# A change to a kernel

A Trainium2 kernel in raw Bass. Each change is traced through the code before it is run; then its result is given, and at the end why.

## The inputs

From the reference program:

~~~python
D_MODEL = 2048
BATCH = 1
SEQ = 256
DEPTH = 1
CHUNK = 64
N_MIXERS = 3
HEAD_DIM = 64
ROPE_THETA = 10000.0
MAX_START_FRAME = 4096
RMS_EPS = 1e-6
SUBLN_EPS = 1e-5
MASK_VALUE = -1e30
SWA_WINDOW = 128
SWA_WINDOW_CHUNKS = SWA_WINDOW // CHUNK
SWA_Q_HEADS = D_MODEL // HEAD_DIM
SWA_KV_HEADS = 8
SWA_GROUP = SWA_Q_HEADS // SWA_KV_HEADS
DIFF_HEADS = D_MODEL // (2 * HEAD_DIM)
DIFF_Q_BLOCK = 128
RWKV_HEAD = 64
RWKV_HEADS = D_MODEL // RWKV_HEAD
RWKV_DECAY_LORA = 96
RWKV_AAA_LORA = 96
RWKV_GATE_LORA = 256
RWKV_LNX_EPS = 64e-5
FFN_HIDDEN = ((8 * D_MODEL // 3 + 255) // 256) * 256
N_SWA_LAYERS = (DEPTH + N_MIXERS - 1) // N_MIXERS
N_DIFF_LAYERS = (DEPTH + N_MIXERS - 2) // N_MIXERS
N_RWKV_LAYERS = DEPTH // N_MIXERS
kernel_name = "hybrid_swa_diff_rwkv7_adaln_sandwich"
~~~

The reference program's inputs, by name, type and shape:

~~~text
x: float32 [1, 256, 2048]
c: float32 [1, 2048]
positions: int32 [1, 256]
mod_w: float32 [1, 2048, 12288]
mod_b: float32 [1, 12288]
norm_g: float32 [1, 4, 2048]
ffn_w_in: float32 [1, 2048, 11264]
ffn_w_out: float32 [1, 5632, 2048]
swa_w_qkv: float32 [1, 2048, 3072]
swa_w_o: float32 [1, 2048, 2048]
swa_sinks: float32 [1, 32]
diff_w_qkv: float32 [0, 2048, 6144]
diff_w_o: float32 [0, 2048, 2048]
diff_lambda: float32 [0, 4, 64]
diff_subln_g: float32 [0, 128]
rwkv_mu: float32 [0, 6, 2048]
rwkv_w_rkv: float32 [0, 3, 2048, 2048]
rwkv_w_o: float32 [0, 2048, 2048]
rwkv_w0: float32 [0, 2048]
rwkv_w1: float32 [0, 2048, 96]
rwkv_w2: float32 [0, 96, 2048]
rwkv_a0: float32 [0, 2048]
rwkv_a1: float32 [0, 2048, 96]
rwkv_a2: float32 [0, 96, 2048]
rwkv_g1: float32 [0, 2048, 256]
rwkv_g2: float32 [0, 256, 2048]
rwkv_k_k: float32 [0, 2048]
rwkv_k_a: float32 [0, 2048]
rwkv_r_k: float32 [0, 32, 64]
rwkv_lnx_g: float32 [0, 2048]
rwkv_lnx_b: float32 [0, 2048]
~~~

## The kernel

This version passes the check below. Parts that the changes do not touch are left out, as marked.

~~~python
from contextlib import ExitStack
import concourse.bass as bass
from concourse import mybir
P = 128
F32 = mybir.dt.float32
F32R = mybir.dt.float32r
I32 = mybir.dt.int32
ACT = mybir.ActivationFunctionType
ALU = mybir.AluOpType
AX = mybir.AxisListType
D = 2048
T = 256
HB = T // P
KT = D // P
N = 512
NB = D // N
HD = 64
HALF = HD // 2
CHUNK = 64
QH = D // HD
# ... lines 21 to 23 left out
FB = F // N
# ... lines 25 to 30 left out
MHALF = D // 2
# ... lines 32 to 38 left out
PI_IN = 3.1415925
TWO_PI = (6.28125, 0.0019350051879882812, 3.0199188e-07)
# ... lines 41 to 47 stand in the diff
        def sem(name):
            return ctx.enter_context(nc.semaphore(name))
# ... lines 50 to 56 left out
        cb = sb("cb", [P, D])
# ... lines 58 to 66 left out
        ones = sb("ones", [P, P])
        gcol = sb("gcol", [P, 4, KT])
        mbias = sb("mbias", [P, 6 * KT])
        modT = sb("modT", [P, 6 * KT])
        acol = sb("acol", [P, KT])
        vcol = sb("vcol", [P, KT])
# ... lines 73 to 86 left out
        def at(name, kb, shape, dt=F32):
            return nc.alloc_sbuf_tensor_at(name, shape, dt, offset=base + int(kb * 1024))
# ... lines 89 to 92 left out
        freq = at("freq", 73.5, [P, HALF])
        ccol = at("ccol", 64, [P, KT])
        ccz = at("ccz", 78, [P, KT, 32])
        gacc = at("gacc", 67, [P, 2, N])
        graw = [at(f"graw{s}", 8 * s, [P, GP * N])[:, :] for s in range(GRING)]
        oThi = at("oThi", 0, [P, KT, T], F32R)
        oTlo = at("oTlo", 16, [P, KT, T], F32R)
        qs = at("qs", 32, [P, HB, N])
        qs0 = at("qs0", 70, [P, HB, N])
        q1a, q1b, q1c = (at(f"q1{e}", kb, [P, HB, N]) for e, kb in (("a", 74), ("b", 32), ("c", 36)))
        qr = at("qr", 36, [P, HB, N])
# ... lines 104 to 109 stand in the diff
        vS = at("vS", 60, [P, KVW])
        pS = at("pS", 62, [P, 2, 2, 4, P])
        pT = at("pT", 70, [P, 2, 2, N])
        whi_g = at("whi_g", 0, [P, WP, N], F32R)
        wlo_g = at("wlo_g", 16, [P, WP, N], F32R)
        whi_in = at("whi_in", 0, [P, 2, WP, N], F32R)
        wlo_in = at("wlo_in", 16, [P, 2, WP, N], F32R)
# ... lines 117 to 123 stand in the diff
        guT = at("guT", 0, [P, FT, T])
        diag3 = at("diag3", 44, [P, 8, P])
        sg = at("sg", 72, [P, HB, N])
        gu = at("gu", 76, [P, HB, N])
        ps = ctx.enter_context(nc.psum_tensor("ps", [P, 8, N], F32))
# ... lines 129 to 131 left out
        w_loaded = [sem(f"w_loaded{s}") for s in range(WRING)]
        hi_done, lo_half, lo_done = sem("hi_done"), sem("lo_half"), sem("lo_done")
        pe_done = sem("pe_done")
        m_loaded = [sem(f"m_loaded{s}") for s in range(MRING)]
        g_loaded = [sem(f"g_loaded{s}") for s in range(GRING)]
        gate_loaded = [sem(f"gate_loaded{s}") for s in range(2)]
        late_loaded = [sem(f"late_loaded{s}") for s in range(4)]
        acc_step = sem("acc_step")
        cz_zero, g_step, g_evac, reduced, mod_added = (
            sem(n) for n in ("cz_zero", "g_step", "g_evac", "reduced", "mod_added"))
        cb_in, g_in, gain_in, cb_pe = sem("cb_in"), sem("g_in"), sem("gain_in"), sem("cb_pe")
        c_in, k_in, x_in, x1_in = sem("c_in"), sem("k_in"), sem("x_in"), sem("x1_in")
        consts = sem("consts")
        id_zero, id_done = sem("id_zero"), sem("id_done")
        silu_c = sem("silu_c")
        setup = sem("setup")
        sines = sem("sines")
        tables = sem("tables")
        xsq, xms, xrs, xn, xt, nT_done = (sem(n) for n in ("xsq", "xms", "xrs", "xn", "xt", "nT_done"))
        a1, hf_done, hhi_done, h_ready = (sem(n) for n in ("a1", "hf_done", "hhi_done", "h_ready"))
        half_done, half_evac = sem("half_done"), sem("half_evac")
        q1_pe, q1_evac, q1_add, q1_sum = sem("q1_pe"), sem("q1_evac"), sem("q1_add"), sem("q1_sum")
        rope_a, rope_b, rope_c = sem("rope_a"), sem("rope_b"), sem("rope_c")
        zeros, v_shift = sem("zeros"), sem("v_shift")
        qk_pe, qT_done, kT_done = sem("qk_pe"), sem("qT_done"), sem("kT_done")
        sc_pe, rmax, m_ready, es_sum, es_done = (
            sem(n) for n in ("sc_pe", "rmax", "m_ready", "es_sum", "es_done"))
        p_exp, den_sum, r_ready, p_act = (
# ... lines 160 to 165 stand in the diff
        hf2, hhi2, h2_ready, a2 = (sem(n) for n in ("hf2", "hhi2", "h2_ready", "a2"))
        nq_done, f3_done, h3_hi, h3_ready = sem("nq_done"), sem("f3_done"), sem("h3_hi"), sem("h3_ready")
        f_half, silu_done, gu_done, gu_pe, guT_done = (
            sem(n) for n in ("f_half", "silu_done", "gu_done", "gu_pe", "guT_done"))
        gk_hi, gk_lo = sem("gk_hi"), sem("gk_lo")
        y2_bank, y2sq, y2sum, y2ms, y2rs, y2_step, y2_gated, y2_diag, y2_pe, y2_act, stored = (
            sem(n) for n in ("y2_bank", "y2sq", "y2sum", "y2ms", "y2rs", "y2_step", "y2_gated", "y2_diag", "y2_pe", "y2_act", "stored"))
# ... lines 173 to 176 left out
        def split_of(q, s):
# ... lines 178 to 180 left out
            if g in (36, 37):
                e = slice(8 * (g - 36), 8 * (g - 35))
                return [t[:, e].rearrange("p (w a) t -> p w (a t)", w=WP) for t in (hThi, hTlo)]
            if g == 40:
                return whi_m, wlo_m
# ... lines 186 to 191 stand in the diff
        @block.sync
        def _(sp):
            def load_w(q, s, src, first=False):
# ... lines 195 to 197 left out
                sp.dma_start(raw[:, s], src).then_inc(w_loaded[s], 16)
            def load_g(n, j):
# ... lines 200 to 202 left out
                sp.dma_start(graw[p % GRING], mod_h[n, j]).then_inc(g_loaded[p % GRING], 16)
            def load_m(n, j):
# ... lines 205 to 207 left out
                src = mod_w[bass.ds(4 * (n - 4 if isinstance(n, int) and n < 8 else n - 8) + f, 1), :,
                            half * MHALF:(half + 1) * MHALF]
                sp.dma_start(mraw[:, j % 4], src.rearrange("a p k -> p (a k)")).then_inc(m_loaded[j % 4], 16)
            def block_src(w, r, col):
                return w[bass.ds(col, 1), r].rearrange("a p t n -> p (a t) n")
            sp.dma_start(ccol[:, :], cT).then_inc(c_in, 16)
            sp.dma_start(cb[0:1, :], crow).then_inc(cb_in, 16)
            def load_first_w(g):
                load_w(g // 4, g % 4, block_src(w_qkv, g // 4, (NB, 0, NB + 1, 1)[g % 4]), first=g < 4)
            def load_block(g):
                if g < 24:
                    src = block_src(w_qkv, g % 4, g // 4 - 2)
                elif g < 40:
                    n, k = WO_ORDER[g - 24]
                    src = block_src(w_o, k, n)
                elif g < 56:
                    c, r = F_FIRST[g - 40]
                    src = block_src(w_in, r, (0, FB, 1, FB + 1)[c])
                else:
                    src = block_src(w_in, g - 56, 2)
# ... lines 228 to 330 left out
            with sp.Fori(0, FT // 4) as i:
                for s in range(4):
                    src = w_out.rearrange("(k s p) (a n) -> s p k a n", p=P, s=4, n=N)[s][:, bass.ds(i, 1)]
# ... lines 334 to 341 left out
        def _(act):
            A = nc.scalar.activation
            def hi(q, s):
# ... lines 345 to 354 left out
                A(split_of(q, s)[0], raw[:, s], ACT.Copy).then_inc(hi_done, 1)
            act.dma_start(mbias[:], modbT).then_inc(g_in, 16)
            for b in range(HB):
                act.dma_start(x0[:, b], x[b * P:(b + 1) * P, :]).then_inc(x_in, 16)
            act.dma_start(gcol[:], gT).then_inc(gain_in, 16)
            for dst, src in ((posi, pos), (freq, invf), (sinkp, sinks)):
                act.dma_start(dst[:], src).then_inc(k_in, 16)
# ... lines 362 to 371 left out
            for b in range(HB):
                act.wait_ge(xrs, b + 1)
# ... lines 374 to 383 stand in the diff
                    A(nT[:, 4 * r:4 * r + 4, b * P:(b + 1) * P],
                      ps[:, X_BANKS[4 * b + r]].rearrange("p (k t) -> p k t", t=P), ACT.Copy).then_inc(nT_done, 1)
            def half_ready(sig, count, q, b):
                if b == 0:
                    act.wait_ge(sig, count)
                else:
                    act.wait_ge(pe_done, 4 * q + 4)
            def q1_part(c, b):
# ... lines 392 to 395 left out
                A((q1a, q1b, q1c)[c][:, b], ps[:, 6 + c % 2], ACT.Copy).then_inc(q1_evac, 1)
            def kqv_out(e, b):
# ... lines 398 to 400 left out
                A((qs, qs0, vr)[e][:, b], ps[:, 2 * e + b], ACT.Copy).then_inc(half_evac, 1)
            sums_out(0)
            hi(0, 0)
            for c in range(4):
                act.wait_ge(hf_done, c + 1)
                A(hThi[:, 4 * c:4 * c + 4], nT[:, 4 * c:4 * c + 4], ACT.Copy).then_inc(hhi_done, 1)
# ... lines 407 to 460 left out
            def evac_q(i, b):
                if b == 0:
                    act.wait_ge(rope_c, i + 1)
                half_ready(half_done, i + 2, 2 + i, b)
                A(qs[:, b], ps[:, b], ACT.Copy).then_inc(half_evac, 1)
# ... lines 466 to 474 left out
            act.wait_ge(half_evac, 6)
# ... lines 476 to 489 left out
            evac_q(2, 0)
            hi_of(20)
# ... lines 492 to 497 stand in the diff
            normalise(1, 0)
            normalise(1, 1)
            hi_of(23)
            pT_out(1)
            qT_out(2)
# ... lines 503 to 508 stand in the diff
            evac_q(3, 1)
            hi_of(25)
            normalise(2, 0)
# ... lines 512 to 517 stand in the diff
                        act.wait_ge(half_done, 6 + w)
                    else:
                        act.wait_ge(pe_done, (32, 33, 36)[w])
                    A(y[:, b, w * N:(w + 1) * N], ps[:, bank + b], ACT.Copy).then_inc(half_evac, 1)
            def square_y(w):
                for b in range(HB):
                    act.wait_ge(half_evac, 10 + 2 * w + b + 1)
                    if w or b:
# ... lines 526 to 538 left out
            hi_of(30)
# ... lines 540 to 563 stand in the diff
            hi_of(39)
# ... lines 565 to 568 left out
            def squares_x1(b):
                for e in range(4):
                    cs = slice(e * N, (e + 1) * N)
# ... lines 572 to 583 left out
            def h2_hi(n):
# ... lines 585 to 590 left out
                A(hThi[:, 4 * r:4 * r + 4, b * P:(b + 1) * P],
                  hf[:, n % 2].rearrange("p (k t) -> p k t", t=P), ACT.Copy).then_inc(hhi2, 1)
# ... lines 593 to 633 left out
            A(guT[:, 0:4, 0:P], ps[:, 2].rearrange("p (k t) -> p k t", t=P), ACT.Copy).then_inc(guT_done, 1)
            hi(14, 0)
            def f1(i, tail):
                q = 10 + 2 * i
                for u in range(2):
                    for s in range(4):
# ... lines 640 to 642 left out
                        if u == 0 and s == 1:
                            act.wait_ge(gu_pe, 2 * i - 1)
                            A(guT[:, bass.ds(4 * i - 4, 4), 0:P],
                              ps[:, 6].rearrange("p (k t) -> p k t", t=P), ACT.Copy).then_inc(guT_done, 1)
                        if u == 0 and s == 3:
                            act.wait_ge(gu_done, 2 * i)
                            for b in range(HB):
# ... lines 650 to 656 stand in the diff
                    act.wait_ge(guT_done, 2 * (FB - 1))
                A(hThi[:, s], guT[:, bass.ds(4 * i + s, 1)].rearrange("p k t -> p (k t)"),
                  ACT.Copy).then_inc(gk_hi, 1)
# ... lines 660 to 663 left out
            A(guT[:, 4 * FB - 4:4 * FB, 0:P], ps[:, 6].rearrange("p (k t) -> p k t", t=P),
              ACT.Copy).then_inc(guT_done, 1)
# ... lines 666 to 682 left out
                  accum_out=ssq[:, n // NB, n % NB:n % NB + 1]).then_inc(y2sq, 1)
# ... lines 684 to 690 stand in the diff
                A(x1[:, b, 3 * N:], ps[:, b], ACT.Copy).then_inc(y2_act, 1)
# ... lines 692 to 700 left out
        def _(dve):
# ... lines 702 to 720 left out
            count = [0]
# ... lines 722 to 827 left out
            def max_and_sinks(i, x):
# ... lines 829 to 842 left out
                V.tensor_tensor(esink[:, x].rearrange("p u t -> p (u t)"),
                                negm[:, x].rearrange("p u t -> p (u t)"),
                                sinkp[:, 16 * i + 8 * x:16 * i + 8 * x + 8], ALU.add).then_inc(es_sum, 1)
            def denominator(i, u):
                dve.wait_ge(p_exp, 2 * i + u + 1)
                dve.wait_ge(es_done, 2 * i + u + 1)
                V.tensor_tensor(den[:, u], den[:, u], esink[:, u], ALU.add).then_inc(den_sum, 1)
                dve.wait_ge(den_sum, 2 * i + u + 1)
                V.reciprocal(den[:, u], den[:, u]).then_inc(r_ready, 1)
            def oT_lo(i):
                for x in range(2):
                    dve.wait_ge(oThi_done, 2 * i + x + 1)
                    hi4 = oThi[:, 4 * i:4 * i + 4, x * P:(x + 1) * P]
# ... lines 856 to 866 stand in the diff
                next(turned)
# ... lines 868 to 870 left out
            keys = rope_parts(0, half_evac, 2, qs, kr[:])
# ... lines 872 to 874 left out
            first_q = rope_parts(1, half_evac, 4, qs0, qr[:])
# ... lines 876 to 902 left out
            mods(42, 1)
# ... lines 904 to 910 stand in the diff
            mods(46, 1)
# ... lines 912 to 917 left out
            denominator(2, 1)
# ... lines 919 to 928 stand in the diff
            max_and_sinks(3, 1)
# ... lines 930 to 938 left out
            oT_lo(3)
# ... lines 940 to 966 stand in the diff
                V.tensor_scalar(stat[:, 6 + b:7 + b], ssq[:, b, 3:4], 1.0 / D, stat[:, 4 + b:5 + b], ALU.mult,
                                ALU.add).then_inc(yms, 1)
            def residual(b):
                dve.wait_ge(z_done, 3 + b)
                dve.wait_ge(yrs, 2 * b + 1)
                for e in range(4):
                    cs = slice(e * N, (e + 1) * N)
                    V.scalar_tensor_tensor(x1[:, b, cs], y[:, b, cs], rstd[:, b:b + 1], x1[:, b, cs], ALU.mult,
                                           ALU.add).then_inc(x1_done, 1)
# ... lines 976 to 980 left out
                V.tensor_reduce(stat[:, b:b + 1], ssq[:, b], AX.X, ALU.add).then_inc(ychain, 1)
                dve.wait_ge(ychain, 3 + b)
                V.tensor_scalar(stat[:, 8 + b:9 + b], stat[:, b:b + 1], 1.0 / D, RMS_EPS, ALU.mult,
                                ALU.add).then_inc(yms, 1)
            def norm_x1(b):
                dve.wait_ge(yrs, 2 * b + 2)
                for e in range(2 - b):
                    cs = slice(e * D // 2, (e + 1) * D // 2)
                    V.tensor_scalar(y[:, b, cs], x1[:, b, cs], rstd[:, 2 + b:3 + b], None,
                                    ALU.mult).then_inc(n2_dve, 1)
# ... lines 991 to 1011 left out
            dve.wait_ge(half_evac, 14)
            dve.wait_ge(ysq, 4)
            gate(slice(0, 2 * N), 2)
# ... lines 1015 to 1021 stand in the diff
            dve.wait_ge(ychain, 2)
            dve.wait_ge(acc_step, MPN * 10)
            V.scalar_tensor_tensor(acol[:, 0:12], modT[:, 4 * KT:4 * KT + 12], 1.0, gcol[:, 2, 0:12], ALU.add,
                                   ALU.mult).then_inc(a2, 1)
# ... lines 1026 to 1082 left out
            def f1(i, with_mod, tail):
# ... lines 1084 to 1096 left out
                for b in range(HB):
# ... lines 1098 to 1102 left out
                    V.tensor_tensor(gu[:, b], sg[:, b], ps[:, 2 + b], ALU.mult).then_inc(gu_done, 1)
            def gk_low(i, s):
                dve.wait_ge(gk_hi, 4 * i + s + 1)
                V.tensor_tensor(hTlo[:, s], guT[:, bass.ds(4 * i + s, 1)].rearrange("p k t -> p (k t)"),
                                hThi[:, s].bitcast(F32), ALU.subtract).then_inc(gk_lo, 1)
# ... lines 1108 to 1114 stand in the diff
            f1(FB - 1, False, True)
            dve.wait_ge(gu_pe, 2 * FB)
# ... lines 1117 to 1119 left out
            def f2(i, end=False):
                for s in range(4):
# ... lines 1122 to 1124 left out
                    elif not end:
# ... lines 1126 to 1131 left out
            def gated_y2(b, *es):
                for e in es:
                    dve.wait_ge(y2sq, NB * b + e + 1)
                    V.tensor_tensor(gated(b, e), ps[:, NB * b + e], grow[:, e * N:(e + 1) * N],
                                    ALU.mult).then_inc(y2_gated, 1)
            def mean_y2(b):
                dve.wait_ge(y2sq, NB * (b + 1))
                V.tensor_reduce(stat[:, 2 + b:3 + b], ssq[:, b], AX.X, ALU.add).then_inc(y2sum, 1)
                dve.wait_ge(y2sum, b + 1)
                V.tensor_scalar(stat[:, 10 + b:11 + b], stat[:, 2 + b:3 + b], 1.0 / D, RMS_EPS, ALU.mult,
                                ALU.add).then_inc(y2ms, 1)
# ... lines 1143 to 1158 left out
        def _(pool):
# ... lines 1160 to 1170 left out
            def diagonals(dst, rnd):
                G.tensor_tensor(dst[:], ident[:].unsqueeze(1).broadcast_to([P, 8, P]),
                                vcol[:, bass.ds(8 * rnd, 8)].unsqueeze(2).broadcast_to([P, 8, P]),
                                ALU.mult).then_inc(diag_done, 1)
            def load_gate(p):
                if p >= 28:
                    pool.wait_ge(pe_done, p - 4)
                    pool.dma_start(glate[p % 4], mod_h[p // GP, p % GP]).then_inc(late_loaded[p % 4], 16)
# ... lines 1179 to 1184 left out
                pool.dma_start(graw[(1, 3)[p % 2]], mod_h[p // GP, p % GP]).then_inc(gate_loaded[p % 2], 16)
# ... lines 1186 to 1196 left out
            load_gate(27)
            load_gate(28)
# ... lines 1199 to 1208 stand in the diff
                inv_root(rstd[:, dst:dst + 1], stat[:, src:src + 1], yrs)
            rstds(0)
            rstds(1)
# ... lines 1212 to 1220 stand in the diff
            pool.wait_ge(y2ms, 2)
            inv_root(rstd[:, 5:6], stat[:, 11:12], y2rs)
        @block.tensor
        def _(pe):
            mm = nc.tensor.matmul
# ... lines 1226 to 1236 left out
            def project(q, s, hT, lT, bank, half_sig, bank_free=None, slot=None, halves=(0, 1), ends=(0, 3),
                        tiles=range(WP)):
                r = s if slot is None else slot
                for b in halves:
                    if s == ends[0] and bank_free is not None:
                        pe.wait_ge(bank_free[0], bank_free[1] + b)
                    for t in tiles:
# ... lines 1244 to 1246 left out
                        last = three(ps[:, bank + b], hT[:, k, b * P:(b + 1) * P], lT[:, k, b * P:(b + 1) * P],
                                     q, r, t, s == ends[0] and t == 0, s == ends[1] and t == WP - 1)
                    if s == ends[1] and b == 0:
                        last.then_inc(half_sig, 1)
                if 1 in halves and WP - 1 in tiles:
                    last.then_inc(pe_done, 1)
            def turn(dst, src):
                return nc.tensor.transpose(dst, src, ident[:, :])
            def sums(n, js):
                for j in js:
                    p = GP * n + j
                    pe.wait_ge(g_loaded[p % GRING], 16 * (p // GRING + 1))
                    if n >= 2 and j == 0:
                        pe.wait_ge(mod_added, n - 1)
                        pe.wait_ge(q1_evac, 2 * n - 2)
                    for t in range(4):
# ... lines 1263 to 1284 stand in the diff
                    if j == 0:
                        pe.wait_ge(oT_ready, 8)
                for t in range(4):
                    last = mm(ps[32 * t:32 * t + 32, bank], ccz[:, 4 * j + t],
                              src[:, t * N:(t + 1) * N], start=j == 0, stop=j == GP - 1)
                last.then_inc(g_step, 1)
            pe.wait_ge(consts, 1)
            pe.wait_ge(cb_in, 16)
            for e in range(NB):
                mm(ps[:, e], ones[0:1, :], cb[0:1, e * N:(e + 1) * N], start=True, stop=True).then_inc(cb_pe, 1)
# ... lines 1295 to 1298 left out
            for b in range(HB):
                pe.wait_ge(xn, b + 1)
                for r in range(4):
                    if 4 * b + r >= 6:
                        pe.wait_ge(nT_done, 4 * b + r - 5)
                    for t in range(4):
                        last = turn(ps[:, X_BANKS[4 * b + r], t * P:(t + 1) * P], x0[:, b, (4 * r + t) * P:(4 * r + t + 1) * P])
                    last.then_inc(xt, 1)
                sums(0, (2 + b,))
            columns(0)
            def last_q(c, b):
# ... lines 1310 to 1313 left out
                for t in range(WP):
# ... lines 1315 to 1317 left out
                    last = three(ps[:, 6 + (b if c == 3 else c % 2)], hThi[:, k, b * P:(b + 1) * P],
# ... lines 1319 to 1336 left out
            def p_turn(i):
                for x in range(2):
                    for u in range(2):
                        pe.wait_ge(p_act, 4 * i + 2 * x + u + 1)
                        for t in range(4):
                            last = turn(ps[:, 2 + 2 * x + u, t * P:(t + 1) * P], pS[:, x, u, t])
                        last.then_inc(pt_pe, 1)
            def k_turn():
                pe.wait_ge(rope_c, 1)
                pe.wait_ge(half_evac, 4)
                for i in range(4):
                    for b in range(HB):
                        last = turn(ps[:, 2 + i // 2, (2 * (i % 2) + b) * P:(2 * (i % 2) + b + 1) * P],
# ... lines 1350 to 1352 left out
            def q_turn(i):
# ... lines 1354 to 1358 left out
                for pr in range(4):
                    for b in range(HB):
                        last = turn(ps[:, 2 + pr // 2, (2 * (pr % 2) + b) * P:(2 * (pr % 2) + b + 1) * P],
# ... lines 1362 to 1364 left out
            def scores(i):
# ... lines 1366 to 1370 left out
                for x in range(2):
                    for y2 in range(2):
                        c = 2 * x + y2
                        keys = slice(max(c - 1, 0) * CHUNK, (c + 1) * CHUNK)
                        for w in range(2):
                            for u in range(2):
                                rows = slice(u * HD, (u + 1) * HD)
                                t = 2 * y2 + w
                                last = mm(ps[:, 2 + 2 * x + u, t * P:t * P + keys.stop - keys.start],
                                          qT[rows, c, 2 * w:2 * w + 2].rearrange("p m q -> p (m q)"),
                                          kT[rows, i, keys], start=True, stop=True)
                    last.then_inc(sc_pe, 1)
            def outputs(i):
# ... lines 1384 to 1386 left out
                for x in range(2):
                    for y2 in range(2):
                        c = 2 * x + y2
                        for u in range(2):
                            cols = slice((2 * i + u) * HD, (2 * i + u + 1) * HD)
                            o = ps[u * HD:(u + 1) * HD, 4 + x].rearrange("p (m t) -> p m t", m=4)
                            v = (vr[0:CHUNK, 0, cols], vr[:, 0, cols], vS[:, cols], vr[:, 1, cols])[c]
                            rows = slice(0, CHUNK if c == 0 else P)
                            last = mm(o[:, :, y2 * CHUNK:(y2 + 1) * CHUNK], v,
                                      pT[rows, x, u, y2 * 256:(y2 + 1) * 256], start=True, stop=True)
                    last.then_inc(pv_pe, 1)
            def q_block(g, halves=(0, 1)):
                project(g // 4, g % 4, hThi, hTlo, 0, half_done, (half_evac, 1 if g < 20 else 7), halves=halves)
            def o_block(g, halves=(0, 1), ends=(0, 3), tiles=range(WP)):
                n, k = WO_ORDER[g - 24]
# ... lines 1402 to 1408 stand in the diff
            project(3, 3, hThi, hTlo, 4, half_done, slot=2, halves=(0,))
            k_turn()
# ... lines 1411 to 1416 left out
            gate_sums(16)
            q_block(16, (1,))
            q_block(17, (0,))
            gate_sums(17)
            q_block(17, (1,))
            gate_sums(18)
# ... lines 1423 to 1427 left out
            gate_sums(19)
            q_block(19, (0,))
            scores(1)
# ... lines 1431 to 1437 stand in the diff
            p_turn(1)
            gate_sums(22)
# ... lines 1440 to 1442 left out
            gate_sums(23)
            q_block(22, (1,))
# ... lines 1445 to 1451 stand in the diff
            o_block(24, (0,))
            gate_sums(27)
            o_block(24, (1,))
# ... lines 1455 to 1461 stand in the diff
            scores(3)
            o_block(26, (1,))
            o_block(27)
            o_block(28)
            o_block(29, (0,))
            p_turn(3)
# ... lines 1468 to 1492 stand in the diff
            def norm_turn(b, rs):
                for r in rs:
# ... lines 1495 to 1501 left out
                    for t in range(4):
                        k = 4 * r + t
                        last = turn(ps[:, H2_BANKS[n], t * P:(t + 1) * P], y[:, b, k * P:(k + 1) * P])
                    last.then_inc(n2_pe, 1)
# ... lines 1506 to 1512 stand in the diff
            norm_turn(0, (2, 3))
            def gu_turn(i, bank=6):
                for b in range(HB):
                    pe.wait_ge(gu_done, 2 * (i - 1) + b + 1)
                    for t in range(4):
                        last = turn(ps[:, bank + b, t * P:(t + 1) * P], gu[:, b, t * P:(t + 1) * P])
                    last.then_inc(gu_pe, 1)
# ... lines 1520 to 1535 left out
            def f1(i, tail):
# ... lines 1537 to 1539 left out
                    if s == 1:
                        gu_turn(i)
# ... lines 1542 to 1551 stand in the diff
            gu_turn(FB)
            def f2(i, first, end):
# ... lines 1554 to 1556 left out
                def part(s, b):
                    tok = slice(b * P, (b + 1) * P)
                    for n in range(NB):
                        if b == 0 and n % 2 == 0:
                            split_ready(G_F2 // 4 + i, s, n // 2)
                        if first and s == 0 and b == 0 and n == 0:
                            pe.wait_ge(silu_done, 2 * FB)
# ... lines 1564 to 1570 stand in the diff
                                     first and s == 0, end and s == 3)
                        if end and s == 3:
                            last.then_inc(y2_bank, 1)
                    return last
                for s in range(2 if end else 4):
                    hidden_ready(s)
                    for b in range(HB):
                        last = part(s, b)
                    last.then_inc(pe_done, 1)
# ... lines 1580 to 1589 left out
            for b in range(HB):
# ... lines 1591 to 1593 left out
                mm(ps[:, b], ident[:, :], x1[:, b, 3 * N:], start=True, stop=False)
                pe.wait_ge(y2_diag, b + 1)
                pe.wait_ge(y2_gated, NB * (b + 1))
                mm(ps[:, b], diag3[:, b], gated(b, 3), start=False, stop=True).then_inc(y2_pe, 1)
# ... lines 1598 to 1601 left out
PE_FREES = {12: 8, 14: 11, 36: 24, 37: 24, 38: 35, 39: 36, 40: 35, 41: 37, 42: 38, 43: 40, 44: 42, 45: 43}
# ... lines 1603 to 1608 stand in the diff
MOD_DVE, MOD_ACT = (0, 4, 5), (1, 2, 6)
def kernel(**inputs):
    import numpy as np
# ... lines 1612 to 1614 left out
    def cols(a):
        return np.ascontiguousarray(a.reshape(-1, P).T)
    def blocks(w):
        a = np.asarray(w)[0]
# ... lines 1619 to 1623 left out
    invf = (np.float32(1.0) / np.power(np.float32(10000.0), power)).astype(np.float32)
    heads = np.arange(QH).reshape(4, 2, 4).transpose(0, 2, 1).reshape(-1)
    rows = (heads[:, None] * HD + np.arange(HD)).reshape(-1)
    sinks = np.asarray(inputs["swa_sinks"])[0].reshape(4, 2, 2, 2).transpose(3, 0, 1, 2)
    sinks = np.broadcast_to(sinks[:, None, :, None, :, None], (2, CHUNK, 4, 2, 2, 2, 2)).reshape(P, 2 * QH)
    w_qkv = np.array(inputs["swa_w_qkv"])
    w_qkv[..., :D] = w_qkv[..., rows]
    w_o = np.asarray(inputs["swa_w_o"])[:, rows]
    arrays = {
        "x": x,
        "crow": np.ascontiguousarray(np.asarray(inputs["c"]).reshape(1, D)),
        "cT": cols(inputs["c"][0]),
        "mod_h": np.concatenate([np.asarray(inputs["mod_w"])[0][:, a:a + D].reshape(GP, 4, P, 4, N)
                                 .transpose(3, 0, 2, 1, 4).reshape(4, GP, P, 4 * N) for a in (0, 2 * D)]),
        "pos": np.ascontiguousarray(np.asarray(inputs["positions"])[0].reshape(HB, P).T),
        "invf": np.ascontiguousarray(np.broadcast_to(invf, (P, HALF))),
# ... lines 1640 to 1646 stand in the diff
        "w_in": blocks(inputs["ffn_w_in"]),
        "w_out": np.ascontiguousarray(inputs["ffn_w_out"][0]),
# ... lines 1649 to 1654 left out
    args.append(nc.dram_tensor("out_0", (T, D), mb.dt.float32, kind="ExternalOutput").ap())
    build(nc, *args)
    r = run(nc, [feed], core_ids=[0])
    return r.results[0]["out_0"].reshape(1, T, D)
~~~

## The check

Each version is built for the chip and then run in the instruction-level simulator with its race detector on. The run must end, and the outputs must be finite and agree with the reference within bounds. A version can fail by a data race, a semaphore race, a deadlock, NaN or inf, wrong values, a read of memory that it has not written, or a refusal by the build. The simulator fills memory that was never written with NaN and refuses most reads of bytes that still belong to an earlier tile. The race detector takes semaphore waits and drains, with what follows from them, as order. Queue order serves between TensorE's matmuls and transposes, except in the row-tile case below; on another engine it does not order a compute instruction's write after an earlier compute instruction's read, whatever the distance. It also counts as data races, when nothing orders them, two engines on one PSUM bank and 32-partition quadrant, reads included; two matmuls from different row tiles of one tiling mode into one bank and quadrant; and two Pool instructions in which different Q7 cores both read or both write the same 16 partitions, the cores being counted from each operand's start partition. A wait on an engine's compute instruction covers its earlier compute instructions. Most reads of SBUF or PSUM bytes last written under another tensor's name are refused, padding included.

## Change 1, to the kernel above

~~~diff
--- before.py
+++ after.py
@@ -41,7 +41,7 @@
 ROUND = 12582912.0
 def after(q, s, n=1):
     return q + (s + n) // 4, (s + n) % 4
-def build(nc, x, crow, cT, mod_h, pos, invf, mod_w, modbT, gT, w_qkv, w_o, sinks, w_in, w_out, out):
+def build(nc, x, crow, cT, mod_h, pos, invf, mod_w, modbT, gbias, gT, grows, w_qkv, w_o, sinks, w_in, w_out, out):
     with ExitStack() as ctx:
         def sb(name, shape, dt=F32):
             return ctx.enter_context(nc.sbuf_tensor(name, shape, dt))
@@ -104,6 +104,7 @@
         rtmp = at("rtmp", 40, [P, HB, N])
         kr = at("kr", 44, [P, HB, KVW])
         gacc2 = at("gacc2", 44, [P, 2, N])
+        gacc3 = at("gacc3", 74, [P, N])
         qT = at("qT", 48, [P, 4, 4, CHUNK])
         kT = at("kT", 52, [P, 4, T])
         vr = at("vr", 56, [P, HB, KVW])
@@ -117,7 +118,6 @@
         y = at("y", 32, [P, HB, D])
         x1 = at("x1", 48, [P, HB, D])
         grow = at("grow", 64, [P, D])
-        diag1 = at("diag1", 72, [P, 8, P])
         junk = at("junk", 76, [P, N])
         hf = at("hf", 76, [P, 2, 4 * P])
         nq3 = at("nq3", 72, [P, 4, T])
@@ -160,6 +160,7 @@
             sem(n) for n in ("p_exp", "den_sum", "r_ready", "p_act"))
         pt_pe, pt_act = sem("pt_pe"), sem("pt_act")
         pv_pe, oThi_done, oT_ready = sem("pv_pe"), sem("oThi_done"), sem("oT_ready")
+        bias_in, rows_in, rows_pe, rows_done = sem("bias_in"), sem("rows_in"), sem("rows_pe"), sem("rows_done")
         vc, diag_done, diag_pe, grow_done = sem("vc"), sem("diag_done"), sem("diag_pe"), sem("grow_done")
         ysq, ychain, yms, yrs, z_done = sem("ysq"), sem("ychain"), sem("yms"), sem("yrs"), sem("z_done")
         x1_done, x1sq, n2_act, n2_dve, n2_pe, hf2_act = (sem(n) for n in ("x1_done", "x1sq", "n2_act", "n2_dve", "n2_pe", "hf2_act"))
@@ -186,6 +187,8 @@
             if g in (41, 42, 43):
                 return ((whi[:, 0], wlo[:, 0]), (whi[:, 1], wlo[:, 1]), (whi_in[:, 0], wlo_in[:, 0]))[g - 41]
             return whi[:, s % 2], wlo[:, s % 2]
+        def gate_acc(n):
+            return (gacc2[:, 0], gacc2[:, 1], gacc3[:, :], gacc2[:, 0])[n - 4]
         def piece_of(j):
             return 2 * (j // 4) + j % 2, j // 2 % 2
         block = ctx.enter_context(nc.Block())
@@ -374,10 +377,17 @@
                 A(x0[:, b], x0[:, b], ACT.Copy, scale=rstd[:, b:b + 1]).then_inc(xn, 1)
             def sums_out(n):
                 act.wait_ge(g_step, GP * (n + 1))
+                if n >= 4:
+                    if n == 7:
+                        act.wait_ge(rows_pe, 1)
+                    A(gate_acc(n), ps[:, (6, 7, 6, 5)[n - 4]], ACT.Copy).then_inc(g_evac, 1)
+                    return
                 if n >= 2:
                     act.wait_ge(reduced, n - 1)
-                sums = gacc if n < 4 else gacc2
-                A(sums[:, n % 2], ps[:, 6 + n % 2 if n < 7 else 5], ACT.Copy).then_inc(g_evac, 1)
+                A(gacc[:, n % 2], ps[:, 6 + n % 2], ACT.Copy).then_inc(g_evac, 1)
+            def gate_bias(n):
+                act.wait_ge(g_evac, n + 1)
+                act.dma_start(gate_acc(n)[1:2, :], gbias[n - 4:n - 3, :]).then_inc(bias_in, 16)
             for b in range(HB):
                 for r in range(4):
                     act.wait_ge(xt, 4 * b + r + 1)
@@ -492,6 +502,7 @@
             probs(1, 0)
             sums_out(4)
             evac_q(2, 1)
+            gate_bias(4)
             hi_of(21)
             probs(1, 1)
             hi_of(22)
@@ -503,6 +514,7 @@
             oT_out(1)
             sums_out(5)
             hi_of(24)
+            gate_bias(5)
             probs(2, 0)
             evac_q(3, 0)
             probs(2, 1)
@@ -512,6 +524,7 @@
             normalise(2, 1)
             hi_of(26)
             sums_out(6)
+            gate_bias(6)
             def copy_y(w, bank):
                 for b in range(HB):
                     if b == 0:
@@ -540,24 +553,23 @@
             pT_out(3)
             oT_out(3)
             hi_of(31)
-            def grow_evac(rnd, b0, n0):
+            def grow_evac(rnd, b0):
                 for e in range(2):
-                    act.wait_ge(diag_pe, n0 + 2 * rnd + e + 1)
+                    act.wait_ge(diag_pe, 2 * rnd + e + 1)
                     A(grow[:, bass.ds((2 * rnd + e) * N, N)], ps[:, b0 + e],
                       ACT.Copy).then_inc(grow_done, 1)
+            sums_out(7)
             hi_of(32)
+            gate_bias(7)
             hi_of(33)
-            sums_out(7)
             copy_y(0, 0)
             square_y(0)
             hi_of(34)
             copy_y(1, 6)
-            grow_evac(0, 4, 0)
             hi_of(35)
             act.wait_ge(g_step, 32)
             hi_of(36)
             square_y(1)
-            grow_evac(1, 6, 0)
             hi_of(37)
             hi_of(38)
             copy_y(2, 2)
@@ -650,7 +662,7 @@
                                 half_ready(f_half, 2 * i + 1, q, b)
                                 A(sg[:, b], ps[:, b], ACT.Silu).then_inc(silu_done, 1)
                         if tail and u == 1 and s in (0, 2):
-                            grow_evac(s // 2, 4, 4)
+                            grow_evac(s // 2, 4)
             def gk(i, s):
                 act.wait_ge(pe_done, G_F2 + 4 * i + s - 3)
                 if isinstance(i, int) and i == 0 and s == 0:
@@ -684,7 +696,7 @@
             def scale_diagonal(b):
                 act.wait_ge(y2rs, b + 1)
                 if b == 0:
-                    act.wait_ge(diag_pe, 8)
+                    act.wait_ge(diag_pe, 4)
                 A(diag3[:, b], ident[:, :], ACT.Copy, scale=rstd[:, 4 + b:5 + b]).then_inc(y2_diag, 1)
             def last_column(b):
                 act.wait_ge(y2_pe, b + 1)
@@ -856,11 +868,11 @@
                     V.tensor_tensor(oTlo[:, 4 * i:4 * i + 4, x * P:(x + 1) * P],
                                     ps[:, 4 + x].rearrange("p (a t) -> p a t", t=P), hi4.bitcast(F32),
                                     ALU.subtract).then_inc(oT_ready, 1)
-            def gate_mod(c):
-                bank = (6, 7, 6, 5)[c]
-                cols = slice(2 * KT + 4 * c, 2 * KT + 4 * c + 4)
-                dve.wait_ge(reduced, 5 + c)
-                V.tensor_tensor(modT[:, cols], ps[:, bank, 0:4], mbias[:, cols], ALU.add).then_inc(mod_added, 1)
+            def gate_row(n):
+                cols = slice((n - 4) * N, (n - 3) * N)
+                dve.wait_ge(rows_pe, n - 3)
+                dve.wait_ge(rows_in, 16)
+                V.tensor_tensor(grow[:, cols], ps[:, ROW_BANKS[n - 4]], grow[:, cols], ALU.mult).then_inc(rows_done, 1)
             def rope_q(i):
                 turned = rope_parts(1 + i, half_evac if i > 1 else q1_sum, 2 * (2 + i) if i > 1 else 2, qs, qr[:])
                 next(turned)
@@ -904,7 +916,6 @@
             rope_q(2)
             denominator(1, 1)
             lo_of(22)
-            gate_mod(0)
             mods(43, 3)
             lo_of(23)
             oT_lo(1)
@@ -919,10 +930,8 @@
             lo_of(25)
             rope_q(3)
             mods(51, 2)
-            gate_mod(1)
             lo_of(26)
             mods(53, 2)
-            gate_mod(2)
             oT_lo(2)
             lo_of(27)
             max_and_sinks(3, 0)
@@ -940,27 +949,28 @@
             mods(66, 1)
             lo_of(31)
             mods(67, 2)
+            gate_row(4)
             lo_of(32)
             mods(69, 2)
+            gate_row(5)
             lo_of(33)
             mods(71, 2)
+            gate_row(6)
             lo_of(34)
-            gate_mod(3)
-            dve.wait_ge(oT_ready, 8)
-            dve.wait_ge(mod_added, 8)
-            V.tensor_tensor(vcol[:, :], modT[:, 2 * KT:3 * KT], gcol[:, 1], ALU.mult).then_inc(vc, 1)
+            gate_row(7)
             mods(73, 2)
             lo_of(35)
             mods(75, 2)
             lo_of(36)
             mods(77, 2)
             def gate(cols, count):
-                dve.wait_ge(grow_done, count)
+                dve.wait_ge(rows_done, count)
                 V.tensor_tensor(y[:, :, cols], y[:, :, cols],
                                 grow[:, cols].unsqueeze(1).broadcast_to([P, HB, cols.stop - cols.start]),
                                 ALU.mult).then_inc(z_done, 1)
             def z_last(b):
                 dve.wait_ge(ysq, 7 + b)
+                dve.wait_ge(rows_done, 4)
                 V.tensor_tensor(y[:, b, 3 * N:], ps[:, b], grow[:, 3 * N:], ALU.mult).then_inc(z_done, 1)
             def norm_y(b):
                 dve.wait_ge(ysq, 7 + b)
@@ -1015,7 +1025,7 @@
             lo(9, 2)
             lo(9, 3)
             dve.wait_ge(ysq, 6)
-            gate(slice(2 * N, 3 * N), 4)
+            gate(slice(2 * N, 3 * N), 3)
             V.tensor_reduce(stat[:, 12:14], ssq[:, :, 0:3], AX.X, ALU.add).then_inc(ychain, 1)
             dve.wait_ge(ychain, 1)
             V.tensor_scalar(stat[:, 4:6], stat[:, 12:14], 1.0 / D, RMS_EPS, ALU.mult, ALU.add).then_inc(ychain, 1)
@@ -1108,7 +1118,6 @@
             for i in range(2, 6):
                 f1(i, True, False)
             dve.wait_ge(acc_step, MPN * 16)
-            dve.wait_ge(diag_done, 2)
             V.tensor_tensor(vcol[:, :], modT[:, 5 * KT:6 * KT], gcol[:, 3], ALU.mult).then_inc(vc, 1)
             with dve.Fori(6, FB - 1) as i:
                 f1(i, False, False)
@@ -1199,10 +1208,8 @@
             load_gate(29)
             load_gate(30)
             load_gate(31)
-            pool.wait_ge(vc, 1)
-            diagonals(diag1, 0)
-            pool.wait_ge(diag_pe, 2)
-            diagonals(diag1, 1)
+            pool.wait_ge(pv_pe, 8)
+            pool.dma_start(grow[:, :], grows).then_inc(rows_in, 16)
             def rstds(n):
                 pool.wait_ge(yms, n + 1)
                 dst, src = n % 2 * 2 + n // 2, 6 + n % 2 * 2 + n // 2
@@ -1212,9 +1219,9 @@
             rstds(2)
             rstds(3)
             pool.wait_ge(lo_done, 4 * (10 + 2 * (FB - 1)) + 4)
-            pool.wait_ge(vc, 2)
+            pool.wait_ge(vc, 1)
             diagonals(diag3, 0)
-            pool.wait_ge(diag_pe, 6)
+            pool.wait_ge(diag_pe, 2)
             diagonals(diag3, 1)
             pool.wait_ge(y2ms, 1)
             inv_root(rstd[:, 4:5], stat[:, 10:11], y2rs)
@@ -1263,22 +1270,30 @@
                         last = mm(ps[32 * t:32 * t + 32, 6 + n % 2], ccz[:, 4 * j + t],
                                   graw[p % GRING][:, t * N:(t + 1) * N], start=j == 0, stop=j == GP - 1)
                     last.then_inc(g_step, 1)
-            def columns(n, bank=None):
+            def columns(n):
                 pe.wait_ge(g_evac, n + 1)
-                if bank is None:
-                    bank = 6 + n % 2
-                acc = gacc if n < 4 else gacc2
                 for f in range(4):
-                    last = mm(ps[:, bank, f:f + 1], acc[:, n % 2, f * P:(f + 1) * P], ones[:, 0:1],
+                    last = mm(ps[:, 6 + n % 2, f:f + 1], gacc[:, n % 2, f * P:(f + 1) * P], ones[:, 0:1],
                               start=True, stop=True)
                 last.then_inc(reduced, 1)
+            def gate_rows(n):
+                pe.wait_ge(bias_in, 16 * (n - 3))
+                if n == 4:
+                    pe.wait_ge(oT_ready, 8)
+                elif n == 6:
+                    pe.wait_ge(g_evac, 8)
+                elif n == 5:
+                    pe.wait_ge(rows_done, 1)
+                else:
+                    pe.wait_ge(rows_done, 2)
+                mm(ps[:, ROW_BANKS[n - 4]], ones[:, :], gate_acc(n), start=True, stop=True).then_inc(rows_pe, 1)
             def gate_sums(p):
                 n, j = p // GP, p % GP
                 if p < 28:
                     src, bank = graw[(1, 3)[p % 2]], 6 + n % 2
                     pe.wait_ge(gate_loaded[p % 2], 16 * ((p - 16) // 2 + 1))
                     if j == 0:
-                        pe.wait_ge(*((q1_sum, n - 3) if n < 6 else (mod_added, 5)))
+                        pe.wait_ge(*((q1_sum, n - 3) if n < 6 else (g_evac, 5)))
                 else:
                     src, bank = glate[p % 4], 5
                     pe.wait_ge(late_loaded[p % 4], 16)
@@ -1402,7 +1417,7 @@
                 pe.wait_ge(oT_ready, 2 * k + 2)
                 bank = (0, 6, 2, 0)[n]
                 if n == 1 and k == 0:
-                    pe.wait_ge(mod_added, 7)
+                    pe.wait_ge(g_evac, 7)
                 free = ((half_evac, 9), None, (pt_act, 13), (half_evac, 11))[n]
                 project(g // 4, k, oThi, oTlo, bank, half_done, free, slot=g % 4, halves=halves, ends=ends,
                         tiles=tiles)
@@ -1431,7 +1446,6 @@
             q_block(19, (1,))
             gate_sums(20)
             q_block(20, (0,))
-            columns(4)
             q_block(20, (1,))
             gate_sums(21)
             q_block(21)
@@ -1445,7 +1459,6 @@
             scores(2)
             gate_sums(24)
             q_block(23, (0,))
-            columns(5)
             gate_sums(25)
             q_block(23, (1,))
             gate_sums(26)
@@ -1455,7 +1468,6 @@
             o_block(25, (0,))
             p_turn(2)
             o_block(25, (1,))
-            columns(6)
             q_turn(3)
             outputs(2)
             o_block(26, (0,))
@@ -1468,25 +1480,23 @@
             o_block(29, (1,))
             outputs(3)
             o_block(30)
-            gate_sums(28)
-            gate_sums(29)
+            for p in range(28, 32):
+                gate_sums(p)
+            gate_rows(4)
             o_block(31)
-            gate_sums(30)
-            gate_sums(31)
-            def spread(src, rnd, bank, n0):
-                pe.wait_ge(diag_done, n0 // 2 + rnd + 1)
+            gate_rows(5)
+            def spread(src, rnd, bank):
+                pe.wait_ge(diag_done, rnd + 1)
                 for e in range(2):
                     for k in range(4):
                         t = mm(ps[:, bank + e, k * P:(k + 1) * P], ones[:, :], src[:, 4 * e + k],
                                start=True, stop=True)
                     t.then_inc(diag_pe, 1)
             o_block(32)
-            columns(7, 5)
+            gate_rows(6)
             o_block(33)
-            spread(diag1, 0, 4, 0)
+            gate_rows(7)
             o_block(34)
-            pe.wait_ge(half_evac, 14)
-            spread(diag1, 1, 6, 0)
             o_block(35)
             for g in (36, 37, 38, 39):
                 o_block(g, (0,))
@@ -1506,7 +1516,7 @@
             for g in (38, 39, 36):
                 o_block(g, (1,), (2, 1))
             o_block(37, (1,), (2, 1), tiles=(0,))
-            pe.wait_ge(grow_done, 4)
+            pe.wait_ge(rows_done, 4)
             pe.wait_ge(half_evac, 16)
             norm_turn(0, (0, 1))
             o_block(37, (1,), (2, 1), tiles=(1, 2, 3))
@@ -1542,10 +1552,10 @@
                 for s in range(4):
                     project(q + 1, s, hThi, hTlo, 2, f_half, (gu_done, 2 * i - 1))
                     if tail and s == 0:
-                        spread(diag3, 0, 4, 4)
+                        spread(diag3, 0, 4)
                     if tail and s == 2:
-                        pe.wait_ge(grow_done, 6)
-                        spread(diag3, 1, 4, 4)
+                        pe.wait_ge(grow_done, 2)
+                        spread(diag3, 1, 4)
             with pe.Fori(2, FB - 1) as i:
                 f1(i, False)
             f1(FB - 1, True)
@@ -1564,7 +1574,7 @@
                         if first and s == 0 and b == 0 and n == 2:
                             pe.wait_ge(gu_done, 2 * FB)
                         if first and s == 0 and b == 1 and n == 0:
-                            pe.wait_ge(grow_done, 8)
+                            pe.wait_ge(grow_done, 4)
                         if first and s == 0 and b == 1 and n == 2:
                             pe.wait_ge(guT_done, 2 * FB)
                         last = three(ps[:, 4 * b + n], hThi[:, s, tok], hTlo[:, s, tok], G_F2 // 4 + i, s, n,
@@ -1603,6 +1613,7 @@
 WO_ORDER = [(0, 0), (0, 1), (1, 0), (1, 1), (0, 2), (1, 2), (2, 0), (0, 3), (1, 3)]
 WO_ORDER += [(2, 1), (2, 2), (2, 3), (3, 0), (3, 1), (3, 2), (3, 3)]
 GATED_ORDER = [(0, 0), (0, 1), (0, 2), (0, 3), (1, 0), (1, 1), (1, 2), (1, 3)]
+ROW_BANKS = (4, 4, 5, 4)
 X_BANKS = (0, 1, 2, 3, 4, 5, 0, 1)
 F_MOD = [(0, 1), (2,), (3,), (4, 5), (6,), (7,), (), ()]
 H2_BANKS = [4, 5, 6, 7, 4, 5, 6, 7]
@@ -1640,7 +1651,9 @@
         "mod_w": np.concatenate([np.asarray(inputs["mod_w"])[0][:, a:b].T.reshape(-1, P, D)
                                  for a, b in ((D, 2 * D), (3 * D, 6 * D))]),
         "modbT": cols(inputs["mod_b"][0]),
+        "gbias": np.ascontiguousarray(np.asarray(inputs["mod_b"])[0][2 * D:3 * D].reshape(4, N)),
         "gT": np.ascontiguousarray(gains),
+        "grows": np.ascontiguousarray(np.broadcast_to(np.asarray(inputs["norm_g"])[0, 1], (P, D))),
         "w_qkv": blocks(w_qkv),
         "w_o": blocks(w_o),
         "sinks": np.ascontiguousarray(sinks),
~~~

### Trace

1. Hunks in order.
- `build` gains DRAM inputs `gbias` and `grows`.
- New SBUF tensor `gacc3` at 74 KiB, [P, N]. `diag1` is gone.
- New semaphores `bias_in`, `rows_in`, `rows_pe`, `rows_done`. New helper `gate_acc(n)`.
- ACT: `sums_out(4..7)` write `gate_acc(n)`. `gate_bias(n)` DMAs one row into partition 1. `grow_evac` loses its first two rounds, and `sums_out(7)` moves earlier.
- DVE: `gate_mod` and the first `vcol` product give way to `gate_row(4..7)`. `gate` and `z_last` wait on `rows_done`.
- Pool: the first two `diagonals` give way to a DMA of `grows` into `grow`. The `vc` and `diag_pe` counts drop.
- PE: `columns(4..7)` become `gate_rows(4..7)` on banks 4, 4, 5, 4. Bank-reuse waits move to `g_evac`, and the spread counts are rebased.
- Host: `gbias` [4, 512], `grows` [128, 2048], `ROW_BANKS`.

2. Arithmetic of the new row. `gate_sums` writes four 32-partition groups through `ccz`, and `gate_rows` multiplies `ones[:, :]` by the whole [128, 512] accumulator. Each output row is then the sum over 128 partitions. The old `columns` summed the same partitions with `ones[:, 0:1]`. The unused partitions other than 1 must be zero; the bias overwrites partition 1. The fill of `ccz` is in omitted lines, so that point rests on them. Shapes agree: K=128, M=128, N=512, one bank.

3. Rebased counts. `diag_pe` now rises only in two late spreads, 2 each: 2, then 4. Pool waits 2 before diagonals round 1, ACT waits 4 in `scale_diagonal`, and `grow_evac` waits 2*rnd+e+1 = 1..4. `grow_done` ends at 4, PE waits 2, then 4. `diag_done` waits are 1 and 2, and `vc` is 1. These agree.

4. PSUM banks for the rows. Can row 4 enter bank 4 while DVE or ACT still reads it? `gate_rows(4)` follows `oT_ready` 8, the last subtraction of `oT_lo(3)`, which itself follows `oThi_done`. Row 5 reuses bank 4 after `rows_done` 1, and row 7 after `rows_done` 2. Row 6 uses bank 5, which holds the n=7 sums, and waits `g_evac` 8. Row 4 can run concurrently with ACT's copy from bank 5 only on a different bank. No bank conflict appears.

5. Possible cycle: `sums_out(7)` waits `rows_pe` 1. `gate_rows(4)` needs `bias_in` 16 and `oT_ready` 8, neither of which depends on `sums_out(7)`. Row 6 needs `g_evac` 8, which then follows. DVE takes the rows in order 4, 5, 6, 7, interleaved with low splits that PE's blocks use; nothing printed closes a loop.

6. `grow` occupies 64 to 72 KiB. It overlaps `pS` (62 to 70) and `pT` (70 to 78). Is the Pool DMA early? `pool.wait_ge(pv_pe, 8)` is the end of `outputs(3)`, two increments for each of four trips, so PE has read all of `pT` and, earlier, `pS`. DVE waits `rows_in` 16 before reading `grow`. Closed.

7. `gate_acc(7)` reuses `gacc2[:, 0]` at 44 to 46 KiB. The ACT write waits `rows_pe` 1, the completion of row 4's matmul, which had waited for the first bias. The later tenant, `y[:, 1, 2*N:3*N]`, also 44 to 46 KiB, is written in `copy_y(2, 2)`, whose last block follows `gate_rows(7)` on PE. Closed for SBUF reuse.

8. `gacc3` spans 74 to 76 KiB. `pT = at("pT", 70, [P, 2, 2, N])` takes 2*2*512*4 = 8192 bytes, so it spans 70 to 78 KiB. Its slice `pT[:, 1, 0]` starts at 70+4 = 74 and ends at 76, so exactly `gacc3`. Are their lifetimes disjoint?

9. ACT order: `normalise(2, 1)`, `hi_of(26)`, `sums_out(6)`, `gate_bias(6)`, and only much later, after `hi_of(30)`, `pT_out(3)`, `oT_out(3)`. PE's `p_turn(3)` comes after `o_block(29, (0,))`, and `outputs(3)` reads `pT[rows, x, u, ...]` for x=1, u=0. So pT's third trip must be written before `outputs(3)`. The call of `pT_out(2)` is in omitted lines, but `pT_out(3)` alone decides.

10. The reader: `gate_rows(6)` stands after `o_block(32)`, long after `outputs(3)`. It reads `gate_acc(6)` = `gacc3`. The last write to those bytes is then the transposed probabilities of trip 3, under the name `pT`. The old code reduced n=6 with `columns(6)` right after `o_block(25)` and kept it in `gacc2`, so it had no such overlap. On every schedule the n=6 sum is gone by the read, so the read would be refused as another tensor's bytes.

11. Does something earlier break at the same bytes? `gate_bias(6)` waits `g_evac` 7, then starts `act.dma_start(gate_acc(n)[1:2, :], ...)`, incrementing `bias_in` on completion. The ACT copy to `pT[:, 1, 0]` also writes partition 1, 74 to 76 KiB. To order them, something before the copy must have waited on the DMA's completion. The only printed waits on `bias_in` are in `gate_rows`, the first of which follows `outputs(3)`, hence follows `pT_out(3)`. ACT itself never waits on it. By the Trainium skill's DMA page, only the full completion semaphore tells that data has landed; the issuing queue gives no order. Thus a DMA write and an ACT write to the same bytes are unordered, and this pair is met before `gate_rows(6)` runs.

12. `bias_in` itself: biases 4, 5 and 6 are issued with no completion wait between them, and `gate_rows(4)` waits just 16. The same DMA page warns that two in-flight DMAs sharing one semaphore can fill each other's count. This is a second weakness, a semaphore race at row 4, and it also leaves the matmul's read of bias 4 unordered. It is met at `gate_rows(4)`, after the `pT` copy.

13. Operand legality: one-partition DMAs into SBUF, fp32 matmuls, and a DVE multiply with one PSUM and one SBUF input are all permitted.

14. Forecast. The overlap of `gacc3` with `pT[:, 1, 0]` is certain. Its first consequence is the unordered pair of the bias DMA and ACT's `pT` copy, a data race. The shared `bias_in` count comes next, then the refused read at `gate_rows(6)`. A data race is the likely first failure, with the refused read as the main alternative.

Verdict before the run: it fails with a data race (chance of passing: 3 in 100).

### Result

The version failed with a data race.

~~~text
RaceCondition: Single-core race (core 0)
WRITE(pT_84) without proper synchronization with prior op WRITE(gacc3_78) that updates bias_in to 48, but this WRITE only waited on bias_in >= 0. The prior op is SDMA packets on HWDGE queue of Activation (qActDynamicHW) engines 0 (#11 on engine 0).
Prior Instruction I-1176 : ACT DMACopy wait:S[g_evac]>=7 out=[dt.float32@gacc3_78_set+512:[[512, 1], [1, 512]]] in=[dt.float32@in_gbias_set+1024:[[512, 1], [1, 512]]] queue=qActDynamicHW mode=Copy oob_is_err=True cce_op=AluOpType.bypass single_packet=False ant_dge_precooked=True  update:S[bias_in]+=16
Current Instruction I-1182 : ACT Activation wait:S[pt_pe]>=11 out=[dt.float32@pT_84_set+1024:[[2048, 128], [1, 512]]] in=[dt.float32@ps_set+2048:[[4096, 128], [1, 512]], 0, 1, 0] func=ActivationFunctionType.Copy  update:S[pt_act]++1
~~~

## Trying a fix

Step 11 found it. `gate_bias(6)`'s DMA into `gacc3` raises `bias_in` to 48; I-1182 is ACT's copy to `pT[:, 1, 0]`, element offset 1024, under `pt_pe` 11 alone. The repair moves `gacc3` off `pT` and, for step 12, gives each bias its own semaphore.

~~~diff
--- before.py
+++ after.py
@@ -105,5 +105,5 @@
         kr = at("kr", 44, [P, HB, KVW])
         gacc2 = at("gacc2", 44, [P, 2, N])
-        gacc3 = at("gacc3", 74, [P, N])
+        gacc3 = at("gacc3", 42, [P, N])
         qT = at("qT", 48, [P, 4, 4, CHUNK])
         kT = at("kT", 52, [P, 4, T])
@@ -161,5 +161,6 @@
         pt_pe, pt_act = sem("pt_pe"), sem("pt_act")
         pv_pe, oThi_done, oT_ready = sem("pv_pe"), sem("oThi_done"), sem("oT_ready")
-        bias_in, rows_in, rows_pe, rows_done = sem("bias_in"), sem("rows_in"), sem("rows_pe"), sem("rows_done")
+        bias_in = [sem(f"bias_in{s}") for s in range(4)]
+        rows_in, rows_pe, rows_done = sem("rows_in"), sem("rows_pe"), sem("rows_done")
         vc, diag_done, diag_pe, grow_done = sem("vc"), sem("diag_done"), sem("diag_pe"), sem("grow_done")
         ysq, ychain, yms, yrs, z_done = sem("ysq"), sem("ychain"), sem("yms"), sem("yrs"), sem("z_done")
@@ -379,4 +380,6 @@
                 act.wait_ge(g_step, GP * (n + 1))
                 if n >= 4:
+                    if n == 6:
+                        act.wait_ge(rope_c, 5)
                     if n == 7:
                         act.wait_ge(rows_pe, 1)
@@ -388,5 +391,5 @@
             def gate_bias(n):
                 act.wait_ge(g_evac, n + 1)
-                act.dma_start(gate_acc(n)[1:2, :], gbias[n - 4:n - 3, :]).then_inc(bias_in, 16)
+                act.dma_start(gate_acc(n)[1:2, :], gbias[n - 4:n - 3, :]).then_inc(bias_in[n - 4], 16)
             for b in range(HB):
                 for r in range(4):
@@ -1278,5 +1281,5 @@
                 last.then_inc(reduced, 1)
             def gate_rows(n):
-                pe.wait_ge(bias_in, 16 * (n - 3))
+                pe.wait_ge(bias_in[n - 4], 16)
                 if n == 4:
                     pe.wait_ge(oT_ready, 8)
@@ -1493,6 +1496,6 @@
                                start=True, stop=True)
                     t.then_inc(diag_pe, 1)
+            gate_rows(6)
             o_block(32)
-            gate_rows(6)
             o_block(33)
             gate_rows(7)
~~~

At 42 to 44 KiB `gacc3` follows `rtmp[:, 1]`, likely last read by the fifth `rope_c`, and precedes `y[:, 1, N:2*N]`, whose copy waits `pe_done` 33. Row 6 now precedes block 32, so that wait covers its read. Row 6 needs only `g_evac` 8 and its bias, both obtainable before block 32. The main risks are the inferred `rope_c` count, a left-out use of `rtmp`, and a fault that the race hid. Chance of passing: 80 in 100.

The patched version passed the check.

The pass confirms that the patched program meets no race in the simulator; it was not run on a chip. The patch cures the overlap and keeps the change. ACT's n=6 copy now waits for the last rope, and row 6 comes before block 32. The count 5 and the free `rtmp` were inferred from left-out lines. No run tested the four bias semaphores, the wait or the move alone.

## Why change 1 failed

The rule that decides the case is on the Trainium skill's DMA page: only the full completion count shows that a DMA's data landed, so a wait on that count, not issue order, makes bytes with a DMA write in flight free for reuse.

Before the change no DMA wrote into the sums: n=6 went to `gacc2[:, 0]`, away from `pT`, and `columns(6)` read it soon after.

A chip would be harmed. Even if the DMA lands early, the `pT` copies overwrite the n=6 sums long before `gate_rows(6)` reads them.

The trace in hindsight. The forecast was right; steps 8 and 11 decided it.

Step 9, "`pT_out(3)` alone decides": the reported write is trip 2 (`pt_pe` 11); the same slice in trip 3 would wait for 15.

Step 4, "Row 4 can run concurrently with ACT's copy from bank 5": `sums_out(7)` first waits `rows_pe` 1, so row 4 has finished.

Step 7, "which had waited for the first bias": a shared `bias_in` of 16 can be filled by several DMAs, as step 12 notes.

Step 12's shared count is a real second fault by the code, which no run reached; the patched version has one semaphore per bias. Step 10's lost sums were not reached either, and the new address removes them. Step 2 rested on left-out lines for `ccz`; the pass supports it in the simulator.

To carry over. When a change gives a buffer a fixed address and makes it live longer, list every tensor over those bytes until its last read, and check that the reuse of the bytes is ordered after any DMA into them, for example by a wait on its full semaphore count, a count that other DMAs in flight cannot fill.
